# A change to a kernel

A Trainium2 kernel in raw Bass. Each change is traced through the code before it is run; then its result is given, and at the end why.

## The inputs

From the reference program:

~~~python
D_MODEL = 1024
BATCH = 1
SEQ = 256
DEPTH = 2
CHUNK = 64
N_EVEN = (DEPTH + 1) // 2
N_ODD = DEPTH // 2
D_POOL = D_MODEL // 2
N_POOL_GROUPS = 4
POOL_WINDOWS = (2, 4, 8, 16)
D_POOL_GROUP = D_POOL // N_POOL_GROUPS
D_CONV = D_MODEL - D_POOL
CONV_WIDTH = 31
D_EVEN_IN = D_POOL + 2 * D_CONV
HEAD_DIM = 64
D_ATTN = D_MODEL // 2
N_ATTN_HEADS = D_ATTN // HEAD_DIM
D_SC = D_MODEL - D_ATTN
SC_WIDTH = 3
Q_BLOCK = 128
D_ODD_IN = 3 * D_ATTN + N_ATTN_HEADS + 3 * D_SC
D_FF = 2816
N_EXPERTS = 8
TOP_K = 2
D_EXPERT = 3584
NORM_EPS = 1e-6
kernel_name = "hybrid_pool_conformer_fox_shortconv_moe"
_drawn_inputs = setup_inputs
def setup_inputs(seed: int = 0) -> dict:
    key = jax.random.key(seed)
    ks = iter(jax.random.split(key, 32))
    def nrm(shape, scale):
        return jax.random.normal(next(ks), shape, jnp.float32) * scale
    def gain(shape):
        return 1.0 + nrm(shape, 0.05)
    E, O = N_EVEN, N_ODD
    head_offsets = jnp.linspace(1.0, 4.0, N_ATTN_HEADS, dtype=jnp.float32)
    return {
        "x": nrm((BATCH, SEQ, D_MODEL), 1.0),
        "ev_norm_mix": gain((E, D_MODEL)),
        "ev_w_in": nrm((E, D_MODEL, D_EVEN_IN), D_MODEL ** -0.5),
        "pool_w": nrm((E, N_POOL_GROUPS, D_POOL_GROUP, D_POOL_GROUP), D_POOL_GROUP ** -0.5),
        "pool_scale": gain((E, D_POOL)),
        "conv_dw_w": nrm((E, CONV_WIDTH, D_CONV), CONV_WIDTH ** -0.5),
        "conv_dw_b": nrm((E, D_CONV), 0.02),
        "conv_ln_g": gain((E, D_CONV)),
        "conv_ln_b": nrm((E, D_CONV), 0.02),
        "ev_w_out": nrm((E, D_POOL + D_CONV, D_MODEL), (D_POOL + D_CONV) ** -0.5),
        "ev_norm_ffn": gain((E, D_MODEL)),
        "ffn_w_gate": nrm((E, D_MODEL, D_FF), D_MODEL ** -0.5),
        "ffn_w_up": nrm((E, D_MODEL, D_FF), D_MODEL ** -0.5),
        "ffn_w_down": nrm((E, D_FF, D_MODEL), D_FF ** -0.5),
        "od_norm_mix": gain((O, D_MODEL)),
        "od_w_in": nrm((O, D_MODEL, D_ODD_IN), D_MODEL ** -0.5),
        "forget_bias": head_offsets[None, :] + nrm((O, N_ATTN_HEADS), 0.1),
        "q_norm_g": gain((O, HEAD_DIM)),
        "k_norm_g": gain((O, HEAD_DIM)),
        "sc_conv_w": nrm((O, SC_WIDTH, D_SC), SC_WIDTH ** -0.5),
        "od_w_out": nrm((O, D_ATTN + D_SC, D_MODEL), (D_ATTN + D_SC) ** -0.5),
        "od_norm_ffn": gain((O, D_MODEL)),
        "router_w": nrm((O, D_MODEL, N_EXPERTS), D_MODEL ** -0.5),
        "router_b": nrm((O, N_EXPERTS), 0.01),
        "moe_w_gate": nrm((O, N_EXPERTS, D_MODEL, D_EXPERT), D_MODEL ** -0.5),
        "moe_w_up": nrm((O, N_EXPERTS, D_MODEL, D_EXPERT), D_MODEL ** -0.5),
        "moe_w_down": nrm((O, N_EXPERTS, D_EXPERT, D_MODEL), D_EXPERT ** -0.5),
    }
def setup_inputs(seed=0):
    import zlib
    import numpy as np
    out = dict(_drawn_inputs(seed))
    spreads = {}
    factors = {'conv_ln_b': 3.723, 'q_norm_g': 4.146, 'k_norm_g': 4.582, 'router_b': 3.09}
    for name, (base, spread) in spreads.items():
        noise = np.random.default_rng([zlib.crc32(name.encode()), seed]).standard_normal(out[name].shape)
        drawn = base * np.exp(spread * noise) if base else spread * noise
        out[name] = __import__('jax').numpy.asarray(drawn.astype(out[name].dtype))
    for name, factor in factors.items():
        out[name] = (out[name] * factor).astype(out[name].dtype)
    return out
~~~

## The kernel

This version passes the check below. Parts that the changes do not touch are left out, as marked.

~~~python
from contextlib import ExitStack
import concourse.bass as bass
from concourse import mybir
F32 = mybir.dt.float32
F32R = mybir.dt.float32r
I32 = mybir.dt.int32
ALU = mybir.AluOpType
ACT = mybir.ActivationFunctionType
AX = mybir.AxisListType
P = 128
UNIT = 2048
RING = 14
HALF = UNIT // 2
SPLITS = 4
AHEAD = 3
EPS = 1e-6
WINDOWS = (2, 4, 8, 16)
NEG = -1.0e30
def build_trunk(nc, a, out):
    T, D = a["x"].shape[1:]
    TT, DT = T // P, D // P
    C = a["pool_scale"].shape[1]
    CT = C // P
    TAPS = a["conv_dw_w"].shape[1]
    STAPS = a["sc_conv_w"].shape[1]
    F = a["ffn_w_gate"].shape[2]
    NH = a["forget_bias"].shape[1]
    HD = a["q_norm_g"].shape[1]
    NE = a["router_w"].shape[2]
    FE = a["moe_w_gate"].shape[3]
    PADC, PADS, PADP = TAPS - 1, STAPS - 1, max(WINDOWS) - 1
    FB = F // 256
    EB = FE // 512
    def cols_unit(w, c0):
        return w[:, c0:c0 + 256].rearrange("(k p) n -> p k n", p=P), DT, 256
    def half_unit(w, k0, c0):
        return w[k0 * P:(k0 + 4) * P, c0:c0 + 512].rearrange("(k p) n -> p k n", p=P), 4, 512
    def rows_unit(w, k0):
        return w[k0 * P:(k0 + 2) * P, :].rearrange("(k p) n -> p k n", p=P), 2, D
# ... lines 40 to 42 left out
    E_IN = 0
    E_OUT = len(units)
    units += [rows_unit(a["ev_w_out"][0], 2 * m) for m in range(DT // 2)]
    FFN = len(units)
# ... lines 47 to 56 left out
    O_IN = len(units)
# ... lines 58 to 61 left out
    O_Q, O_K, O_V, O_SX, O_SC, O_SB = O_IN, O_IN + 2, O_IN + 4, O_IN + 6, O_IN + 8, O_IN + 10
    O_OUT = len(units)
    units += [rows_unit(a["od_w_out"][0], 2 * m) for m in range(DT // 2)]
    MOE = len(units)
# ... lines 66 to 78 left out
    with ExitStack() as ctx:
        def sb(name, shape, dt=F32):
            return ctx.enter_context(nc.sbuf_tensor(name, shape, dt))
        def sem(name):
            return ctx.enter_context(nc.semaphore(name))
        FR = 64 + NH
        HR = 32 + 2 * NH
# ... lines 86 to 105 left out
        PTAPS, DIAGS = 12, 8
        VTAPS = TAPS - PTAPS
        UW = T + PTAPS - 1
        diag_hi, diag_lo = (x[:, :, :].rearrange("p a b -> p (a b)").rearrange("p (g n) -> p g n", n=P) for x in (hhi, hlo))
        def u_part(lo, j):
            if j < 3:
                return (xlo if lo else xhi)[:, CT:, :].rearrange("p c t -> p (c t)")[:, j * UW:(j + 1) * UW]
            return wflo[:, :, :].rearrange("p k r -> p (k r)")[:, lo * UW:(lo + 1) * UW]
        ARENA = 6152
        arena = sb("arena", [P, ARENA])
        class Phase:
            def __init__(self):
                self.at = 0
            def take(self, *dims):
                n = 1
                for x in dims:
                    n *= x
                flat = arena[:, self.at:self.at + n]
                self.at += n
                assert self.at <= ARENA
                if len(dims) == 1:
                    return flat
                if len(dims) == 2:
                    return flat.rearrange("p (a b) -> p a b", a=dims[0])
                return flat.rearrange("p (a b c) -> p a b c", a=dims[0], b=dims[1])
# ... lines 131 to 155 left out
        hrT = moe.take(DT, T)
# ... lines 157 to 173 left out
        before = sb("before", [P, P])
        identw = sb("identw", [P, 3 * P], F32R)
        causal = sb("causal", [P, 3 * P], F32R)
        pick = sb("pick", [FR, NH], F32R)
        eps = sb("eps", [P, 1])
        iota = sb("iota", [P, T])
        qkg = sb("qkg", [P, 2])
        fb = sb("fb", [FR, 1])
        wf = sb("wf", [P, DT, NH])
        rms_qk = sb("rms_qk", [P, TT, 2 * NH])
        rq = sb("rq", [P, TT, HR])
        wr = sb("wr", [P, DT, NE])
        rb = sb("rb", [P, NE])
        rmax = sb("rmax", [P, 2 * NH, 4])
        idx = sb("idx", [P, TT, 8], mybir.dt.uint32)
        pos = sb("pos", [P, TT, 2 * NE + 1])
        comb = sb("comb", [P, TT, 2 * NE + 1])
        gslot = sb("gslot", [P, 1])
        cnt = sb("cnt", [P, 2])
        over = sb("over", [P, 1], I32)
        bank = [ctx.enter_context(nc.psum_tensor(f"bank{i}", [P, 512], F32)) for i in range(8)]
# ... lines 195 to 211 left out
        normed_ready = sem("normed_ready")
        turned = sem("turned")
# ... lines 214 to 278 left out
        hr_lo = sem("hr_lo")
        hr_hi = sem("hr_hi")
        logits_done = sem("logits_done")
        r_step = sem("r_step")
# ... lines 283 to 298 left out
        ylo_ready = sem("ylo_ready")
        scattered = sem("scattered")
        added = sem("added")
        out_ready = sem("out_ready")
        out_stored = sem("out_stored")
        rows, n = {}, 0
        for name, k in (("ev_norm_mix", DT), ("ev_norm_ffn", DT), ("od_norm_mix", DT),
                        ("pool_scale", CT), ("conv_dw_b", CT), ("conv_ln_g", CT), ("conv_ln_b", CT)):
            rows[name] = (n, k)
            n += k
        SCW = n
        NV = n + STAPS * CT
        ND = TAPS * CT
        def col(name, k):
            i = rows[name][0] + k
            return vcol[:, i:i + 1]
        norms = ("ev_norm_mix", "ev_norm_ffn", "od_norm_mix")
        VECTORS, SMALL = 16 * (len(rows) + 2), 16 * (8 + FR // NH)
        def view(u, k):
            return ring[:, u % RING, :].rearrange("p (k n) -> p k n", k=k)
        def half_shape(u):
            k = (units[u] if u < MOE else (None, (4 if expert_units[(u - MOE) % PER][2] is not None else 2)))[1]
            return (DT, P) if k == DT else (k // 2, UNIT // k)
        def raw_half(u, h):
            k, n_ = half_shape(u)
            if k == DT:
                return view(u, DT)[:, :, h * P:(h + 1) * P]
            return ring[:, u % RING, h * HALF:(h + 1) * HALF].rearrange("p (k n) -> p k n", k=k)
        def split_half(part, u, h):
            return part[:, (2 * u + h) % SPLITS, :].rearrange("p (k n) -> p k n", k=half_shape(u)[0])
        SHORT_BANKS = (7, 0, 1, 7)
        LOADS_PER = 16 * (PER // RING)
        ROUTER_STEPS = 2 + 2 * TT + 1
        def split_hi(eng, x, i=None):
            u, h = x // 2, x % 2
            if h == 0:
                eng.wait_ge(loaded[u % RING], 16 * (u // RING + 1) + (0 if i is None else i * LOADS_PER))
            if x >= SPLITS:
                eng.wait_ge(half_done, x - SPLITS + 1 + (0 if i is None else i * 2 * PER))
            eng.activation(split_half(whi, u, h), raw_half(u, h), ACT.Copy).then_inc(hi_ready, 1)
        def split_lo(eng, x, i=None):
            u, h = x // 2, x % 2
            eng.wait_ge(hi_ready, x + 1 + (0 if i is None else i * 2 * PER))
            eng.tensor_tensor(split_half(wlo, u, h), raw_half(u, h), split_half(whi, u, h).bitcast(F32),
                              ALU.subtract).then_inc(lo_ready, 1)
        def run(eng, expert):
            with eng.Fori(0, NE - 1) as i:
                expert(i, False)
            eng.wait_ge(over_ready, 1)
            more = eng.value_load(over[0:1, 0:1], min_val=0, max_val=1)
            with eng.If(more == 1):
                with eng.Fori(NE - 1, 2 * NE - 1) as i:
                    expert(i, False)
                expert(2 * NE - 1, True)
            with eng.Else():
                expert(NE - 1, True)
# ... lines 355 to 376 left out
            def load_expert(i, e, j):
                name, k0, c0 = expert_units[j]
                u = MOE + j
                if c0 is None:
                    src = a[name][0][e, k0 * P:(k0 + 2) * P, :].rearrange("(k p) n -> p k n", p=P)
                else:
                    src = a[name][0][e, k0 * P:(k0 + 4) * P, c0:c0 + 512].rearrange("(k p) n -> p k n", p=P)
                sp.wait_ge(lo_ready, i * (2 * PER) + 2 * (u - RING + 1))
                sp.dma_start(view(u, 2 if c0 is None else 4), src).then_inc(loaded[u % RING], 16)
# ... lines 386 to 398 left out
        def _(pool):
            n = [0]
            def chain(ins):
                n[0] += 1
                ins.then_inc(pool_const, 1)
                pool.wait_ge(pool_const, n[0])
# ... lines 405 to 427 left out
            for r in range(P // HD):
                pool.memset(headmean[r * HD:(r + 1) * HD, r:r + 1], 1.0 / HD).then_inc(consts, 1)
                pool.wait_ge(consts, 4 + r)
            pool.wait_ge(turned, 4)
            pool.memset(xpad, 0.0).then_inc(consts, 1)
            m = [0]
            def step(ins):
                m[0] += 1
                ins.then_inc(pool_step, 1)
                pool.wait_ge(pool_step, m[0])
            L = PADP + T
# ... lines 439 to 445 left out
            for g in range(CT):
# ... lines 447 to 449 left out
                pool.wait_ge(pooled_ready, g + 1)
            pool.wait_ge(half_done, 2 * O_IN)
            pool.memset(wfhi.bitcast(F32), 0.0).then_inc(wide_ready, 1)
            pool.memset(wflo[:, :, :].bitcast(F32), 0.0).then_inc(wide_ready, 1)
# ... lines 454 to 459 left out
        def _(s):
            cursor = [0]
            def splits_to(n_):
                while cursor[0] < n_:
                    split_hi(s, cursor[0])
                    cursor[0] += 1
            def after_half(n_):
                splits_to(n_ + AHEAD)
                s.wait_ge(half_done, n_)
            def squares(k):
                for t in range(TT):
                    if k:
                        s.wait_ge(resid_ready, 4 * (k - 1) + 2 * t + 2)
                    s.activation(normed[:, t, :], resid[:, t, :], ACT.Square, accum_out=ss[:, k, t:t + 1]).then_inc(sq_done, 1)
                s.wait_ge(sq_done, TT * (k + 1))
                s.activation(ss[:, k, :], ss[:, k, :], ACT.Sqrt, bias=eps[:, 0:1], scale=1.0 / D).then_inc(rms_ready, 1)
            def gain(k):
                for d in range(DT):
                    if d % 2 == 0:
                        s.wait_ge(turned, 4 * k + d // 2 + 1)
                    s.activation(xhi[:, d, :], bank[d // 2][:, (d % 2) * T:(d % 2 + 1) * T], ACT.Copy,
                                 scale=col(norms[k], d)).then_inc(xhi_ready, 1)
            s.wait_ge(pool_const, 1)
            s.wait_ge(x_loaded, 16)
# ... lines 484 to 486 left out
            gain(0)
            s.activation(dround[:, :], dcol[:, 0:ND], ACT.Copy).then_inc(dround_ready, 1)
            def diagonals(n0, n1):
                for n_ in range(n0, n1):
                    i = (VTAPS + n_ % PTAPS) * CT + n_ // PTAPS
                    if n_ >= DIAGS:
                        s.wait_ge(tap_done, n_ - DIAGS + 1)
                    s.activation(diag_hi[:, n_ % DIAGS, :], ident[:, :], ACT.Copy, scale=dcol[:, i:i + 1]).then_inc(diag_ready, 1)
                    s.activation(diag_lo[:, n_ % DIAGS, :], ident[:, :], ACT.Copy, scale=drest[:, i:i + 1]).then_inc(diag_ready, 1)
            s.wait_ge(drest_ready, 1)
            for j in range(2):
# ... lines 498 to 501 left out
            for j in range(2):
                after_half(2 * (E_IN + 5 + j))
                if j == 1:
                    s.wait_ge(u_ready, 2)
                    for c in range(CT):
                        s.activation(u_part(0, c), upad[:, c, VTAPS:], ACT.Copy).then_inc(uhi_ready, 1)
                s.activation(xpad[:, 2 * j:2 * j + 2, PADP:], bank[j][:, :].rearrange("p (c t) -> p c t", c=2),
                             ACT.Copy).then_inc(xpad_ready, 1)
            splits_to(2 * E_OUT + SPLITS)
            diagonals(DIAGS, CT * PTAPS)
            for g in range(CT):
                s.wait_ge(poolmix_done, g // 2 + 1)
                s.activation(xhi[:, g, :], bank[2 + g // 2][:, (g % 2) * T:(g % 2 + 1) * T], ACT.Copy,
                             scale=col("pool_scale", g)).then_inc(xhi_ready, 1)
            for j in range(CT):
                s.wait_ge(xc_ready, j + 1)
                s.activation(csq[:, j, :], cacc[:, j, :], ACT.Square).then_inc(csq_ready, 1)
            splits_to(2 * E_OUT + SPLITS + 2)
            s.wait_ge(cvar_done, 1)
            s.activation(crms[:, 0, :], bank[5][:, 0:T], ACT.Sqrt, bias=eps[:, 0:1]).then_inc(crms_ready, 1)
            splits_to(2 * E_OUT + SPLITS + 3)
            for j in range(CT):
                s.wait_ge(cn_ready, j + 1)
                s.activation(csq[:, j, :], cacc[:, j, :], ACT.Silu, bias=col("conv_ln_b", j),
                             scale=col("conv_ln_g", j)).then_inc(cout_ready, 1)
                s.wait_ge(cout_ready, j + 1)
                s.activation(xhi[:, CT + j, :], csq[:, j, :], ACT.Copy).then_inc(xhi_ready, 1)
            splits_to(2 * FFN)
            squares(1)
            splits_to(2 * FFN + SPLITS)
            gain(1)
            for j in range(FB):
                after_half(2 * (ffn_gate[j] + 1))
                if j >= 2:
                    s.wait_ge(hid_ready, j - 1)
                s.activation(gated[:, j % 2, :], bank[4 + j % 2][:, :], ACT.Silu).then_inc(silu_ready, 1)
                splits_to(2 * (ffn_up[j] + 1) + AHEAD)
                s.wait_ge(hid_ready, j + 1)
                if j >= 2:
                    s.wait_ge(half_done, 2 * (ffn_down[j - 2] + 1))
                s.activation(hhi[:, j % 2, :], hidden[:, j % 2, :], ACT.Copy).then_inc(hhi_ready, 1)
            splits_to(2 * O_IN)
            squares(2)
            splits_to(2 * O_IN + SPLITS)
            s.wait_ge(small_loaded, SMALL)
            s.wait_ge(wide_ready, 1)
            for r in (0, 64):
                s.activation(wfhi[:, :, r:r + NH], wf[:, :, :], ACT.Copy).then_inc(wf_hi, 1)
            gain(2)
            s.wait_ge(f_step, 2)
            s.activation(fl[0:FR, 2, :], fl[0:FR, 1, :], ACT.Exp, scale=-1.0).then_inc(f_act, 1)
            s.wait_ge(f_act, 1)
            s.activation(fl[0:FR, 3, :], fl[0:FR, 2, :], ACT.Ln, bias=1.0).then_inc(f_act, 1)
            for m in range(4):
                after_half(2 * (O_Q + m + 1))
                s.activation(qsq[:, m, :], bank[4 + m][:, :], ACT.Square).then_inc(qsq_ready, 1)
            splits_to(2 * (O_V + 1) + AHEAD)
            s.wait_ge(qms_done, 1)
            s.activation(rms_qk[:, :, :], bank[2][:, 0:TT * 2 * NH].rearrange("p (t n) -> p t n", t=TT), ACT.Sqrt,
                         bias=eps[:, 0:1]).then_inc(qrms_ready, 1)
            s.wait_ge(rq_turned, 1)
            s.activation(rqT, bank[3][0:HR, 0:T], ACT.Copy).then_inc(rqhi_ready, 1)
            after_half(2 * (O_V + 2))
            for t in range(TT):
                s.activation(v[:, t, :], bank[t][:, :], ACT.Copy).then_inc(v_ready, 1)
            for j in range(2):
                after_half(2 * (O_SX + j + 1))
                s.wait_ge(qk_ready, j + 1)
                s.activation(sxs[:, 2 * j:2 * j + 2, :], bank[j][:, :].rearrange("p (c t) -> p c t", c=2),
                             ACT.Copy).then_inc(sx_copied, 1)
            def attention_hi(i):
                h, q = i // 2, i % 2
                r = (h % 2) * HD
                s.wait_ge(o_done, i + 1)
                s.activation(ohi[r:r + HD, h // 2, q * P:(q + 1) * P], bank[2 + i % 2][r:r + HD, 0:P],
                             ACT.Copy).then_inc(o_hi, 1)
            def short_part(j):
                s.wait_ge(short_ready, j + 1)
                s.activation(xhi[:, CT + j, :], sacc[:, j, :], ACT.Copy).then_inc(short_hi, 1)
            for i in range(2 * NH + 2):
                if i < 2 * NH:
                    nk = (i % 2 + 1) * P
                    s.wait_ge(max_ready, i + 1)
                    s.activation(probs[:, i % 2, 0:nk], bank[4 + i % 2][:, 0:nk], ACT.Exp, bias=rmax[:, i, 1:2],
                                 accum_out=rmax[:, i, 2:3]).then_inc(exp_ready, 1)
                if i >= 2:
                    attention_hi(i - 2)
                splits_to(2 * O_SC + i // 2 + AHEAD)
            s.dma_start(grow, a["od_norm_ffn"][0:1, :].to_broadcast([P, D])).then_inc(grow_loaded, 16)
            splits_to(2 * O_OUT + SPLITS)
            s.wait_ge(half_done, 2 * O_OUT)
            for j in range(CT):
                short_part(j)
            splits_to(2 * MOE)
            squares(3)
            for b in (2, 3):
                s.wait_ge(turned, 12 + b + 1)
                s.activation(hrT[:, 2 * b:2 * b + 2, :], bank[b][:, :].rearrange("p (c t) -> p c t", c=2),
                             ACT.Copy).then_inc(hr_hi, 1)
            s.wait_ge(r_step, ROUTER_STEPS)
            s.activation(lg[:, :, 10, 1], lg[:, :, 10, 0], ACT.Exp).then_inc(r_exp, 1)
            splits_to(2 * MOE + AHEAD)
            def gathered_hi(k):
                for h in range(2):
                    s.wait_ge(gathered, 2 * k + h + 1)
                    s.activation(xhi[:, 4 * h:4 * h + 4, 0:P], bank[(7, 1)[h]][:, :].rearrange("p (c t) -> p c t", c=4),
                                 ACT.Copy).then_inc(ehi_ready, 1)
            gathered_hi(0)
            def expert(i, last):
                mine = [2 * MOE + AHEAD]
                def more(n_):
                    while mine[0] < min(2 * MOE + n_, 2 * (MOE + PER) + (0 if last else AHEAD)):
                        split_hi(s, mine[0], i)
                        mine[0] += 1
                def after(n_):
                    more(n_ + AHEAD)
                    s.wait_ge(half_done, i * (2 * PER) + 2 * MOE + n_)
                for c in range(EB + 1):
                    if c < EB:
# ... lines 621 to 623 left out
                    if c >= 1:
                        if c == EB:
                            more(2 * (moe_down[c - 2] + 2) + AHEAD)
                        s.wait_ge(ehidT_done, 1 + i * EB + c)
                        s.activation(hhi[:, (c - 1) % 2, :], bank[6][:, :], ACT.Copy).then_inc(ehidT_hi, 1)
                if not last:
                    gathered_hi(i + 1)
                after(2 * PER)
                s.wait_ge(dispT_ready, 2 * i + 2)
                for h in range(2):
                    s.activation(yhi[:, h, :, :], bank[4 + h][:, :].rearrange("p (c n) -> p c n", c=4), ACT.Copy,
                                 scale=gslot[:, 0:1]).then_inc(yhi_ready, 1)
            run(s, expert)
        @block.tensor
        def _(pe):
            def product(dst, lhs, rhs, start, stop):
                pe.matmul(dst, lhs[0], rhs[0], start=start, stop=False)
                pe.matmul(dst, lhs[0], rhs[1], start=False, stop=False)
                return pe.matmul(dst, lhs[1], rhs[0], start=False, stop=stop)
            def halves(u, i=None):
                for h in range(2):
                    x = 2 * u + h
                    pe.wait_ge(lo_ready, x + 1 + (0 if i is None else i * 2 * PER))
                    yield h, split_half(whi, u, h), split_half(wlo, u, h)
            def cols_half(u, c, wh, wl, b, tiles_before=None):
                for k in range(DT):
                    if tiles_before is not None:
                        pe.wait_ge(xlo_ready, tiles_before + k + 1)
                    mm = product(bank[b][:, c * T:(c + 1) * T], (wh[:, k, :], wl[:, k, :]),
                                 (xhi[:, k, :], xlo[:, k, :]), k == 0, k == DT - 1)
                mm.then_inc(half_done, 1)
            def cols_product(u, b, tiles_before=None):
                for c, wh, wl in halves(u):
                    cols_half(u, c, wh, wl, b, tiles_before if c == 0 else None)
            def rows_product(u, lhs, first, last):
                for k, wh, wl in halves(u):
                    for t in range(TT):
                        for h in range(2):
                            cols = slice(h * 512, (h + 1) * 512)
                            mm = product(bank[2 * t + h][:, :], lhs(k, t), (wh[:, 0, cols], wl[:, 0, cols]),
                                         first and k == 0, last and k == 1)
                            if last and k == 1 and (t, h) != (TT - 1, 1):
                                mm.then_inc(sum_done, 1)
                    mm.then_inc(half_done, 1)
            def turn(k):
                for b in range(4):
                    for c in range(2):
                        for t in range(TT):
                            d = 2 * b + c
                            if d == 0:
                                pe.wait_ge(normed_ready, TT * (k if k < 3 else 4) + t + 1)
                            mm = pe.transpose(bank[b][:, c * T + t * P:c * T + (t + 1) * P],
                                              normed[:, t, d * P:(d + 1) * P], ident[:, :])
                    mm.then_inc(turned, 1)
            def out_product(u0, ms, tiles_before=None, source=(xhi, xlo)):
                for m in ms:
                    if tiles_before is not None:
                        pe.wait_ge(xlo_ready, tiles_before + 2 * m + 2)
                    rows_product(u0 + m, lambda k, t: tuple(x[:, 2 * m + k, t * P:(t + 1) * P] for x in source),
                                 m == 0, m == DT // 2 - 1)
# ... lines 684 to 741 left out
            def v_half(u, h, wh, wl):
                for k in range(2):
                    for t in range(TT):
                        kk = 4 * u + 2 * h + k
                        mm = product(bank[t][:, :], tuple(x[:, kk, t * P:(t + 1) * P] for x in (xhi, xlo)),
                                     (wh[:, k, :], wl[:, k, :]), kk == 0, kk == DT - 1)
                mm.then_inc(half_done, 1)
# ... lines 749 to 766 left out
            def spread_rq(m):
                if m >= 2:
                    pe.wait_ge(qk_ready, m - 1)
                for c in range(2):
                    mm = pe.matmul(bank[2 + m % 2][:, c * T:(c + 1) * T], heads[:, (2 * m + c) * P:(2 * m + c + 1) * P], rqT,
                                   start=True, stop=True)
                mm.then_inc(spread, 1)
# ... lines 774 to 784 left out
            def scores(i):
# ... lines 786 to 795 left out
                pe.matmul(b[:, 0:T], fsum[:, q * P:(q + 1) * P], w.to_broadcast([FR, T]), start=False, stop=False)
                pe.matmul(b[:, 0:T], w.to_broadcast([FR, P]), fneg[:, 0:T], start=False, stop=True).then_inc(score_done, 1)
            def turn_probs(i):
                nk = (i % 2 + 1) * P
                pe.wait_ge(p_ready, i + 1)
                if i >= 1:
                    pe.wait_ge(pT_ready, i)
                for c in range(nk // P):
                    mm = pe.transpose(bank[6][:, c * P:(c + 1) * P], probs[:, i % 2, c * P:(c + 1) * P], ident[:, :])
                mm.then_inc(pT_done, 1)
            def attend(i):
                h, q = i // 2, i % 2
                r = (h % 2) * HD
                pe.wait_ge(pT_ready, i + 1)
                if i >= 2:
                    pe.wait_ge(o_lo, i - 1)
                for c in range(q + 1):
                    mm = pe.matmul(bank[2 + i % 2][r:r + HD, 0:P], v[:, c, h * HD:(h + 1) * HD],
                                   probsT[:, i % 2, c * P:(c + 1) * P], start=(c == 0), stop=(c == q))
                mm.then_inc(o_done, 1)
# ... lines 816 to 830 left out
                    attend(i - 2)
            pe.wait_ge(o_lo, 2 * NH)
            out_product(O_OUT, range(CT // 2), source=(ohi, olo))
            pe.wait_ge(short_lo, CT)
            out_product(O_OUT, range(CT // 2, DT // 2))
            turn(3)
            pe.wait_ge(hr_lo, 2)
            pe.wait_ge(hr_hi, 2)
            for t in range(TT):
                for k in range(DT):
                    mm = pe.matmul(bank[4 + t][:, 0:NE], hrT[:, k, t * P:(t + 1) * P], wr[:, k, :],
                                   start=(k == 0), stop=(k == DT - 1))
                mm.then_inc(logits_done, 1)
            pe.wait_ge(mask_ready, 1)
            pe.matmul(bank[6][:, 0:NE], before[:, :], lg[:, 0, 8, :], start=True, stop=True).then_inc(count_done, 1)
            pe.matmul(bank[7][:, 0:NE], ones[:, 0:P], lg[:, 0, 8, :], start=True, stop=False)
            pe.matmul(bank[7][:, 0:NE], before[:, :], lg[:, 1, 8, :], start=False, stop=True).then_inc(count_done, 1)
            pe.matmul(bank[5][:, 0:NE], ones[:, 0:P], lg[:, 0, 8, :], start=True, stop=False)
            pe.matmul(bank[5][:, 0:NE], ones[:, 0:P], lg[:, 1, 8, :], start=False, stop=True).then_inc(count_done, 1)
            def gather(k):
                pe.wait_ge(disp_ready, 2 * k + 2)
                for h in range(2):
                    for c in range(4):
                        for t in range(TT):
                            d = 4 * h + c
                            mm = pe.matmul(bank[(7, 1)[h]][:, c * P:(c + 1) * P], normed[:, t, d * P:(d + 1) * P],
                                           disp[:, t, :], start=(t == 0), stop=(t == TT - 1))
                    mm.then_inc(gathered, 1)
            gather(0)
            for free in (dispT_done, ehidT_done):
                pe.sem_inc(free, 1)
            def expert(i, last):
                def up_product(j, b):
                    for g in range(2):
                        for h, wh, wl in halves(MOE + j + g, i):
                            for k in range(2):
                                kk = 4 * g + 2 * h + k
                                mm = product(bank[b][:, :], (xhi[:, kk, 0:P], xlo[:, kk, 0:P]),
                                             (wh[:, k, :], wl[:, k, :]), kk == 0, kk == DT - 1)
                            mm.then_inc(half_done, 1)
# ... lines 871 to 912 left out
                for h in range(2):
                    pe.wait_ge(ylo_ready, 1 + i * 2 + h + 1)
                    for t in range(TT):
                        b = bank[(1, 3, 6, 7)[2 * h + t]]
                        pe.matmul(b[:, :], dispT[:, t, :], yhi[:, h, :, :], start=True, stop=False)
                        pe.matmul(b[:, :], dispT[:, t, :], ylo[:, h, :, :], start=False,
                                  stop=True).then_inc(scattered, 1)
            run(pe, expert)
        @block.vector
        def _(d):
            cursor = [0]
            def splits_to(n_):
                while cursor[0] < n_:
                    split_lo(d, cursor[0])
                    cursor[0] += 1
            def after_half(n_):
                splits_to(n_ + AHEAD)
                d.wait_ge(half_done, n_)
# ... lines 931 to 940 left out
            def normalize(k):
                d.wait_ge(rms_ready, k + 1)
                d.reciprocal(rstd[:, k, :], ss[:, k, :]).then_inc(rstd_ready, 1)
                d.wait_ge(rstd_ready, k + 1)
                for t in range(TT):
                    d.tensor_scalar(normed[:, t, :], resid[:, t, :], rstd[:, k, t:t + 1], None, ALU.mult).then_inc(normed_ready, 1)
            def scaled_lo(dst, src, scale, hi):
                return d.scalar_tensor_tensor(out=dst, in0=src, scalar=scale, in1=hi.bitcast(F32), op0=ALU.mult,
                                              op1=ALU.subtract)
            def gain(k):
                for n_ in range(DT):
                    if n_ % 2 == 0:
                        d.wait_ge(xhi_ready, DT * (k if k == 0 else k + 1) + n_ + 2)
                    scaled_lo(xlo[:, n_, :], bank[n_ // 2][:, (n_ % 2) * T:(n_ % 2 + 1) * T], col(norms[k], n_),
                              xhi[:, n_, :]).then_inc(xlo_ready, 1)
            sums = [0]
            def residual(u):
                splits_to(2 * u)
                for t in range(TT):
                    for h in range(2):
                        if (t, h) != (TT - 1, 1):
                            sums[0] += 1
                            d.wait_ge(sum_done, sums[0])
                        else:
                            d.wait_ge(half_done, 2 * u)
                        r = resid[:, t, h * 512:(h + 1) * 512]
                        d.tensor_tensor(r, r, bank[2 * t + h][:, :], ALU.add).then_inc(resid_ready, 1)
# ... lines 968 to 974 left out
            def tap(s_, j):
                w = dcol[:, s_ * CT + j:s_ * CT + j + 1]
                src = upad[:, j, s_:s_ + T]
                if s_ == 0:
                    ins = d.tensor_scalar(cacc[:, j, :], src, w, col("conv_dw_b", j), ALU.mult, ALU.add)
                else:
                    d.wait_ge(conv_step, (j // 2) * 2 * VTAPS + (s_ - 1) * 2 + j % 2 + 1)
                    ins = d.scalar_tensor_tensor(out=cacc[:, j, :], in0=src, scalar=w, in1=cacc[:, j, :],
                                                 op0=ALU.mult, op1=ALU.add)
                ins.then_inc(conv_step, 1)
            d.wait_ge(consts, 1)
            for j in range(2):
                splits_to(2 * (E_IN + 2 * j + 2) + AHEAD)
                d.wait_ge(sig_ready, j + 1)
                d.tensor_tensor(upad[:, 2 * j:2 * j + 2, PADC:], bank[4 + 2 * j][:, :].rearrange("p (c t) -> p c t", c=2),
                                sig[:, j, :].rearrange("p (c t) -> p c t", c=2), ALU.mult).then_inc(u_ready, 1)
                d.wait_ge(u_ready, j + 1)
                for s_ in range(8 * j, VTAPS if j else 8):
# ... lines 993 to 1005 left out
            def add_taps(g):
                d.wait_ge(tap_done, (2 * g + 2) * PTAPS)
                d.wait_ge(conv_step, (g + 1) * 2 * VTAPS)
                r = cacc[:, 2 * g:2 * g + 2, :]
                d.tensor_tensor(r, r, bank[6 + g][:, :].rearrange("p (c t) -> p c t", c=2), ALU.add).then_inc(conv_ready, 1)
# ... lines 1011 to 1025 left out
            for j in range(CT):
                d.wait_ge(xc_ready, j + 1)
                d.wait_ge(csq_ready, j + 1)
                d.tensor_tensor(cacc[:, j, :], cacc[:, j, :], crms[:, 1, :], ALU.mult).then_inc(cn_ready, 1)
            for j in range(CT):
                d.wait_ge(xhi_ready, DT + CT + j + 1)
                d.tensor_tensor(xlo[:, CT + j, :], csq[:, j, :], xhi[:, CT + j, :].bitcast(F32), ALU.subtract).then_inc(xlo_ready, 1)
            splits_to(2 * FFN)
            residual(FFN)
            normalize(1)
            splits_to(2 * FFN + SPLITS)
            gain(1)
            for j in range(FB):
                splits_to(2 * (ffn_gate[j] + 1) + AHEAD)
                after_half(2 * (ffn_up[j] + 1))
                d.wait_ge(silu_ready, j + 1)
                if j >= 2:
                    d.wait_ge(hhi_ready, j - 1)
                d.tensor_tensor(hidden[:, j % 2, :], gated[:, j % 2, :], bank[6 + j % 2][:, :], ALU.mult).then_inc(hid_ready, 1)
                if j >= 2:
                    d.wait_ge(half_done, 2 * (ffn_down[j - 2] + 1))
# ... lines 1047 to 1063 left out
            d.wait_ge(f_step, 1)
            d.scalar_tensor_tensor(out=az, in0=z, scalar=-1.0, in1=z, op0=ALU.mult, op1=ALU.max).then_inc(f_step, 1)
            d.wait_ge(f_act, 2)
            d.scalar_tensor_tensor(out=z, in0=z, scalar=0.0, in1=lse, op0=ALU.min, op1=ALU.subtract).then_inc(f_step, 1)
            d.wait_ge(f_step, 3)
            d.tensor_tensor_scan(F_, ones[0:FR, :], z, 0.0, ALU.mult, ALU.add).then_inc(f_ready, 1)
            d.wait_ge(f_ready, 1)
            d.tensor_copy(fsum, F_).then_inc(f_ready, 1)
            d.wait_ge(f_ready, 2)
            d.tensor_tensor(fsum[64:FR, :], F_[64:FR, :], fsum[64:FR, :].bitcast(F32), ALU.subtract).then_inc(f_ready, 1)
            d.wait_ge(f_ready, 3)
            d.tensor_scalar(fneg, fsum.bitcast(F32), -1.0, None, ALU.mult).then_inc(f_ready, 1)
            d.tensor_scalar(qkg[:, 0:1], qkg[:, 0:1], float(HD) ** -0.5, None, ALU.mult).then_inc(f_ready, 1)
            splits_to(2 * (O_V + 1) + AHEAD)
            d.wait_ge(qrms_ready, 1)
# ... lines 1079 to 1096 left out
            def short_in(j):
                d.wait_ge(half_done, 2 * (O_SC + j + 1))
                d.wait_ge(sx_copied, j + 1)
                d.tensor_tensor(spad[:, 2 * j:2 * j + 2, PADS:],
                                bank[SHORT_BANKS[j]][:, :].rearrange("p (c t) -> p c t", c=2),
                                sxs[:, 2 * j:2 * j + 2, :], ALU.mult).then_inc(z_ready, 1)
            short = [(s_, 2 * g + j) for g in range(2) for s_ in range(STAPS) for j in range(2)]
            def short_count(s_, j):
                return short.index((s_, j)) + 1
            def short_tap(s_, j):
                w = vcol[:, SCW + s_ * CT + j:SCW + s_ * CT + j + 1]
                src = spad[:, j, s_:s_ + T]
                if s_ == 0:
                    d.wait_ge(z_ready, j // 2 + 2)
                    ins = d.tensor_scalar(sacc[:, j, :], src, w, None, ALU.mult)
                else:
                    d.wait_ge(s_step, short_count(s_ - 1, j))
                    ins = d.scalar_tensor_tensor(out=sacc[:, j, :], in0=src, scalar=w, in1=sacc[:, j, :],
                                                 op0=ALU.mult, op1=ALU.add)
                ins.then_inc(s_step, 1)
            def short_gate(j):
                d.wait_ge(half_done, 2 * (O_SB + j // 2 + 1))
                d.wait_ge(s_step, short_count(STAPS - 1, j))
                d.tensor_tensor(sacc[:, j, :], sacc[:, j, :],
                                bank[SHORT_BANKS[2 + j // 2]][:, (j % 2) * T:(j % 2 + 1) * T],
                                ALU.mult).then_inc(short_ready, 1)
            def short_rest(j):
                d.wait_ge(short_hi, j + 1)
                d.tensor_tensor(xlo[:, CT + j, :], sacc[:, j, :], xhi[:, CT + j, :].bitcast(F32),
                                ALU.subtract).then_inc(short_lo, 1)
            def softmax_max(i):
                nk = (i % 2 + 1) * P
                d.wait_ge(score_done, i + 1)
                d.tensor_reduce(rmax[:, i, 0:1], bank[4 + i % 2][:, 0:nk], AX.X, ALU.max).then_inc(max_step, 1)
                d.wait_ge(max_step, i + 1)
                d.tensor_scalar(rmax[:, i, 1:2], rmax[:, i, 0:1], -1.0, None, ALU.mult).then_inc(max_ready, 1)
            def softmax_norm(i):
                nk = (i % 2 + 1) * P
                d.wait_ge(exp_ready, i + 1)
                d.reciprocal(rmax[:, i, 3:4], rmax[:, i, 2:3]).then_inc(p_step, 1)
                d.wait_ge(p_step, i + 1)
                d.tensor_scalar(probs[:, i % 2, 0:nk], probs[:, i % 2, 0:nk], rmax[:, i, 3:4], None,
                                ALU.mult).then_inc(p_ready, 1)
            def copy_pT(i):
                nk = (i % 2 + 1) * P
                d.wait_ge(pT_done, i + 1)
                d.tensor_copy(probsT[:, i % 2, 0:nk], bank[6][:, 0:nk]).then_inc(pT_ready, 1)
            def attention_lo(i):
                h, q = i // 2, i % 2
                r = (h % 2) * HD
                d.wait_ge(o_hi, i + 1)
                d.tensor_tensor(olo[r:r + HD, h // 2, q * P:(q + 1) * P], bank[2 + i % 2][r:r + HD, 0:P],
                                ohi[r:r + HD, h // 2, q * P:(q + 1) * P].bitcast(F32), ALU.subtract).then_inc(o_lo, 1)
# ... lines 1150 to 1167 left out
                splits_to(2 * O_SC + i // 2 + AHEAD)
            splits_to(2 * O_OUT + SPLITS)
            for j in range(CT):
                short_rest(j)
            residual(MOE)
            normalize(3)
            d.wait_ge(grow_loaded, 16)
            for t in range(TT):
                d.wait_ge(normed_ready, 6 + t + 1)
                d.tensor_tensor(normed[:, t, :], normed[:, t, :], grow, ALU.mult).then_inc(normed_ready, 1)
            for b in (0, 1):
                d.wait_ge(turned, 12 + b + 1)
                d.tensor_copy(hrT[:, 2 * b:2 * b + 2, :], bank[b][:, :].rearrange("p (c t) -> p c t", c=2)).then_inc(hr_lo, 1)
            r = [0]
            def chain(ins):
                r[0] += 1
                ins.then_inc(r_step, 1)
                d.wait_ge(r_step, r[0])
            chain(d.memset(pos[:, :, 2 * NE:], -1.0))
# ... lines 1187 to 1217 left out
            def dispatch(k):
                for t in range(TT):
                    d.tensor_scalar(disp[:, t, :], iota[:, 0:P], pos[:, t, bass.ds(k, 1)], None,
                                    ALU.is_equal).then_inc(disp_ready, 1)
            def gathered_lo(k):
                for h in range(2):
                    d.wait_ge(ehi_ready, 2 * k + h + 1)
                    d.tensor_tensor(xlo[:, 4 * h:4 * h + 4, 0:P], bank[(7, 1)[h]][:, :].rearrange("p (c t) -> p c t", c=4),
                                    xhi[:, 4 * h:4 * h + 4, 0:P].bitcast(F32), ALU.subtract).then_inc(elo_ready, 1)
# ... lines 1227 to 1236 left out
                def more(n_):
                    while mine[0] < min(2 * MOE + n_, 2 * (MOE + PER) + (0 if last else AHEAD)):
                        split_lo(d, mine[0], i)
                        mine[0] += 1
                def after(n_):
                    more(n_ + AHEAD)
                    d.wait_ge(half_done, i * (2 * PER) + 2 * MOE + n_)
# ... lines 1244 to 1277 left out
def kernel(**inputs):
# ... lines 1279 to 1284 left out
    for name, value in inputs.items():
        value = np.ascontiguousarray(value)
        arrays[f"in_{name}"] = value
        args[name] = nc.dram_tensor(f"in_{name}", value.shape, mybir.dt.from_np(value.dtype), kind="ExternalInput").ap()
    shape = inputs["x"].shape
    result = nc.dram_tensor("out_x", shape, F32, kind="ExternalOutput").ap()
# ... lines 1291 to 1294 left out
~~~

## The check

Each version is built for the chip and then run in the instruction-level simulator with its race detector on. The run must end, and the outputs must be finite and agree with the reference within bounds. A version can fail by a data race, a semaphore race, a deadlock, NaN or inf, wrong values, a read of memory that it has not written, or a refusal by the build. The simulator fills memory that was never written with NaN and refuses most reads of bytes that still belong to an earlier tile. The race detector takes semaphore waits and drains, with what follows from them, as order. Queue order serves between TensorE's matmuls and transposes, except in the row-tile case below; on another engine it does not order a compute instruction's write after an earlier compute instruction's read, whatever the distance. It also counts as data races, when nothing orders them, two engines on one PSUM bank and 32-partition quadrant, reads included; two matmuls from different row tiles of one tiling mode into one bank and quadrant; and two Pool instructions in which different Q7 cores both read or both write the same 16 partitions, the cores being counted from each operand's start partition. A wait on an engine's compute instruction covers its earlier compute instructions. Most reads of SBUF or PSUM bytes last written under another tensor's name are refused, padding included.

## Change 1, to the kernel above

~~~diff
--- before.py
+++ after.py
@@ -184,6 +184,7 @@
         rq = sb("rq", [P, TT, HR])
         wr = sb("wr", [P, DT, NE])
         rb = sb("rb", [P, NE])
+        unused = sb("unused", [P, 8])
         rmax = sb("rmax", [P, 2 * NH, 4])
         idx = sb("idx", [P, TT, 8], mybir.dt.uint32)
         pos = sb("pos", [P, TT, 2 * NE + 1])
@@ -302,7 +303,7 @@
         out_ready = sem("out_ready")
         out_stored = sem("out_stored")
         rows, n = {}, 0
-        for name, k in (("ev_norm_mix", DT), ("ev_norm_ffn", DT), ("od_norm_mix", DT),
+        for name, k in (("ev_norm_mix", DT), ("ev_norm_ffn", DT), ("od_norm_mix", DT), ("od_norm_ffn", DT),
                         ("pool_scale", CT), ("conv_dw_b", CT), ("conv_ln_g", CT), ("conv_ln_b", CT)):
             rows[name] = (n, k)
             n += k
@@ -326,6 +327,7 @@
             return ring[:, u % RING, h * HALF:(h + 1) * HALF].rearrange("p (k n) -> p k n", k=k)
         def split_half(part, u, h):
             return part[:, (2 * u + h) % SPLITS, :].rearrange("p (k n) -> p k n", k=half_shape(u)[0])
+        KEEP = (0, 28, 28, 36, 16)
         SHORT_BANKS = (7, 0, 1, 7)
         LOADS_PER = 16 * (PER // RING)
         ROUTER_STEPS = 2 + 2 * TT + 1
@@ -466,7 +468,12 @@
             def after_half(n_):
                 splits_to(n_ + AHEAD)
                 s.wait_ge(half_done, n_)
+            def table(func):
+                s.activation(unused[:, tables[0]:tables[0] + 1], eps[:, 0:1], func)
+                tables[0] += 1
+            tables = [0]
             def squares(k):
+                table(ACT.Sqrt)
                 for t in range(TT):
                     if k:
                         s.wait_ge(resid_ready, 4 * (k - 1) + 2 * t + 2)
@@ -513,6 +520,7 @@
                 s.wait_ge(poolmix_done, g // 2 + 1)
                 s.activation(xhi[:, g, :], bank[2 + g // 2][:, (g % 2) * T:(g % 2 + 1) * T], ACT.Copy,
                              scale=col("pool_scale", g)).then_inc(xhi_ready, 1)
+            table(ACT.Sqrt)
             for j in range(CT):
                 s.wait_ge(xc_ready, j + 1)
                 s.activation(csq[:, j, :], cacc[:, j, :], ACT.Square).then_inc(csq_ready, 1)
@@ -526,7 +534,7 @@
                              scale=col("conv_ln_g", j)).then_inc(cout_ready, 1)
                 s.wait_ge(cout_ready, j + 1)
                 s.activation(xhi[:, CT + j, :], csq[:, j, :], ACT.Copy).then_inc(xhi_ready, 1)
-            splits_to(2 * FFN)
+            splits_to(2 * FFN + 2)
             squares(1)
             splits_to(2 * FFN + SPLITS)
             gain(1)
@@ -540,7 +548,7 @@
                 if j >= 2:
                     s.wait_ge(half_done, 2 * (ffn_down[j - 2] + 1))
                 s.activation(hhi[:, j % 2, :], hidden[:, j % 2, :], ACT.Copy).then_inc(hhi_ready, 1)
-            splits_to(2 * O_IN)
+            splits_to(2 * O_IN + 2)
             squares(2)
             splits_to(2 * O_IN + SPLITS)
             s.wait_ge(small_loaded, SMALL)
@@ -552,6 +560,7 @@
             s.activation(fl[0:FR, 2, :], fl[0:FR, 1, :], ACT.Exp, scale=-1.0).then_inc(f_act, 1)
             s.wait_ge(f_act, 1)
             s.activation(fl[0:FR, 3, :], fl[0:FR, 2, :], ACT.Ln, bias=1.0).then_inc(f_act, 1)
+            table(ACT.Sqrt)
             for m in range(4):
                 after_half(2 * (O_Q + m + 1))
                 s.activation(qsq[:, m, :], bank[4 + m][:, :], ACT.Square).then_inc(qsq_ready, 1)
@@ -578,6 +587,7 @@
             def short_part(j):
                 s.wait_ge(short_ready, j + 1)
                 s.activation(xhi[:, CT + j, :], sacc[:, j, :], ACT.Copy).then_inc(short_hi, 1)
+            table(ACT.Exp)
             for i in range(2 * NH + 2):
                 if i < 2 * NH:
                     nk = (i % 2 + 1) * P
@@ -592,12 +602,13 @@
             s.wait_ge(half_done, 2 * O_OUT)
             for j in range(CT):
                 short_part(j)
-            splits_to(2 * MOE)
+            splits_to(2 * MOE + 2)
             squares(3)
-            for b in (2, 3):
-                s.wait_ge(turned, 12 + b + 1)
-                s.activation(hrT[:, 2 * b:2 * b + 2, :], bank[b][:, :].rearrange("p (c t) -> p c t", c=2),
-                             ACT.Copy).then_inc(hr_hi, 1)
+            for n_ in range(DT // 2, DT):
+                s.wait_ge(turned, 12 + n_ // 2 + 1)
+                s.activation(hrT[:, n_, :], bank[n_ // 2][:, (n_ % 2) * T:(n_ % 2 + 1) * T], ACT.Copy,
+                             scale=col("od_norm_ffn", n_)).then_inc(hr_hi, 1)
+            table(ACT.Exp)
             s.wait_ge(r_step, ROUTER_STEPS)
             s.activation(lg[:, :, 10, 1], lg[:, :, 10, 0], ACT.Exp).then_inc(r_exp, 1)
             splits_to(2 * MOE + AHEAD)
@@ -665,13 +676,18 @@
                             if last and k == 1 and (t, h) != (TT - 1, 1):
                                 mm.then_inc(sum_done, 1)
                     mm.then_inc(half_done, 1)
+            def keep_clock(n_, b=4):
+                for _ in range(n_):
+                    pe.matmul(bank[b][:, 0:T], identw[:, P:2 * P], identw[:, P:P + T], start=True, stop=True)
             def turn(k):
+                if k:
+                    keep_clock(KEEP[k])
                 for b in range(4):
                     for c in range(2):
                         for t in range(TT):
                             d = 2 * b + c
                             if d == 0:
-                                pe.wait_ge(normed_ready, TT * (k if k < 3 else 4) + t + 1)
+                                pe.wait_ge(normed_ready, TT * k + t + 1)
                             mm = pe.transpose(bank[b][:, c * T + t * P:c * T + (t + 1) * P],
                                               normed[:, t, d * P:(d + 1) * P], ident[:, :])
                     mm.then_inc(turned, 1)
@@ -834,13 +850,14 @@
             pe.wait_ge(short_lo, CT)
             out_product(O_OUT, range(CT // 2, DT // 2))
             turn(3)
-            pe.wait_ge(hr_lo, 2)
-            pe.wait_ge(hr_hi, 2)
             for t in range(TT):
                 for k in range(DT):
+                    if t == 0:
+                        pe.wait_ge(hr_lo if k < DT // 2 else hr_hi, k % (DT // 2) + 1)
                     mm = pe.matmul(bank[4 + t][:, 0:NE], hrT[:, k, t * P:(t + 1) * P], wr[:, k, :],
                                    start=(k == 0), stop=(k == DT - 1))
                 mm.then_inc(logits_done, 1)
+            keep_clock(KEEP[4], 6)
             pe.wait_ge(mask_ready, 1)
             pe.matmul(bank[6][:, 0:NE], before[:, :], lg[:, 0, 8, :], start=True, stop=True).then_inc(count_done, 1)
             pe.matmul(bank[7][:, 0:NE], ones[:, 0:P], lg[:, 0, 8, :], start=True, stop=False)
@@ -856,6 +873,7 @@
                             mm = pe.matmul(bank[(7, 1)[h]][:, c * P:(c + 1) * P], normed[:, t, d * P:(d + 1) * P],
                                            disp[:, t, :], start=(t == 0), stop=(t == TT - 1))
                     mm.then_inc(gathered, 1)
+            pe.wait_ge(normed_ready, TT * 5)
             gather(0)
             for free in (dispT_done, ehidT_done):
                 pe.sem_inc(free, 1)
@@ -955,7 +973,7 @@
                               xhi[:, n_, :]).then_inc(xlo_ready, 1)
             sums = [0]
             def residual(u):
-                splits_to(2 * u)
+                splits_to(2 * u + 2)
                 for t in range(TT):
                     for h in range(2):
                         if (t, h) != (TT - 1, 1):
@@ -1030,7 +1048,6 @@
             for j in range(CT):
                 d.wait_ge(xhi_ready, DT + CT + j + 1)
                 d.tensor_tensor(xlo[:, CT + j, :], csq[:, j, :], xhi[:, CT + j, :].bitcast(F32), ALU.subtract).then_inc(xlo_ready, 1)
-            splits_to(2 * FFN)
             residual(FFN)
             normalize(1)
             splits_to(2 * FFN + SPLITS)
@@ -1171,13 +1188,14 @@
                 short_rest(j)
             residual(MOE)
             normalize(3)
+            for n_ in range(DT // 2):
+                d.wait_ge(turned, 12 + n_ // 2 + 1)
+                d.tensor_scalar(hrT[:, n_, :], bank[n_ // 2][:, (n_ % 2) * T:(n_ % 2 + 1) * T], col("od_norm_ffn", n_),
+                                None, ALU.mult).then_inc(hr_lo, 1)
             d.wait_ge(grow_loaded, 16)
+            d.wait_ge(turned, 16)
             for t in range(TT):
-                d.wait_ge(normed_ready, 6 + t + 1)
                 d.tensor_tensor(normed[:, t, :], normed[:, t, :], grow, ALU.mult).then_inc(normed_ready, 1)
-            for b in (0, 1):
-                d.wait_ge(turned, 12 + b + 1)
-                d.tensor_copy(hrT[:, 2 * b:2 * b + 2, :], bank[b][:, :].rearrange("p (c t) -> p c t", c=2)).then_inc(hr_lo, 1)
             r = [0]
             def chain(ins):
                 r[0] += 1
~~~

### Trace

1. Hunks in order.
- `unused` [P, 8] F32 is added to SBUF.
- `rows` gains `("od_norm_ffn", DT)`. `n`, `SCW`, `NV` and `VECTORS` move.
- `KEEP` is a Python tuple.
- `table(func)` runs one ScalarE activation from `eps` into one column of `unused`. It is called in `squares`, before the conv squares, after `Ln`, before attention and before the router `Exp`.
- ScalarE `splits_to` at FFN, O_IN and MOE becomes two halves longer.
- The ScalarE `hrT` copies become four per-tile scaled copies on banks 2 and 3, so `hr_hi` reaches 4.
- `keep_clock` adds TensorE matmuls into bank 4 before turns 1 to 3, and into bank 6 after the logits.
- `turn(3)` waits on `normed_ready` 7 and 8 instead of 9 and 10.
- The logits wait per tile on `hr_lo`/`hr_hi`. `gather(0)` is preceded by `normed_ready` 10.
- VectorE `residual` splits to `2 * u + 2`, and one separate `splits_to(2 * FFN)` goes.
- VectorE `hrT` scaling (banks 0 and 1) now precedes the in-place multiply by `grow`, which waits for `turned` 16.

2. Columns of `rows`. Before: 3*8 + 4*4 = 40, so SCW = 40 and NV = 40 + 12 = 52. After: 48 and 60. `col("od_norm_ffn", 0)` is column 24, the last is 31, and `pool_scale` starts at 32. Every reader goes through `col` or `SCW`, so they move together, and `norms` still has three names. `VECTORS` becomes 16*(8 + 2) = 160. The allocation of `vcol` and the loop that loads the rows are left out. `NV` is computed after the printed allocations, and `dcol[:, 0:ND]` is sliced with ND = 124, which suggests full-width P buffers. 60 stays below 128. The visible lines agree; the hidden ones remain a small risk.

3. `table` indices. `squares` is called for k = 0, 1, 2, 3, giving four columns. The Sqrt before the conv squares, the Sqrt after `Ln`, the Exp before attention and the Exp before the router give four more. `tables[0]` ends at 8 and the last column written is 7, inside [P, 8]. `tables = [0]` is bound before any call. Nobody reads `unused`, so no write meets a read. The input `eps` is read after `s.wait_ge(pool_const, 1)`, the wait that already guards `bias=eps[:, 0:1]`; its writer is left out. No semaphore is moved. Square roots and exponentials of 1e-6 are finite.

4. Can the longer splits deadlock? With `residual(FFN)`, VectorE does halves up to x = 2*FFN+1. `split_lo` waits `hi_ready` 2*FFN+2. ScalarE's last `split_hi` there waits `half_done` x - 4 + 1 = 2*FFN - 2, so TensorE must finish halves through 2*FFN-3. Those need `lo_ready` 2*FFN-2, which VectorE gives earlier in its cursor, and `xlo` tiles that VectorE wrote before `residual`. ScalarE has issued all `xhi` tiles before `splits_to(2 * FFN + 2)`. The last TensorE half needs `lo_ready` 2*FFN, also earlier than the sum waits. No cycle. The removed `splits_to(2 * FFN)` is covered inside `residual`.

5. Same at O_IN and MOE. At O_IN, ScalarE has done every `hhi` copy before its splits; VectorE's part of that phase is partly left out. At MOE, ScalarE does `short_part` for all j first and VectorE does `short_rest` first, so `short_lo` reaches 4 and TensorE can finish O_OUT. Two MOE halves are below AHEAD = 3, so the later `splits_to(2 * MOE + AHEAD)` adds only one and `mine` still starts in the right place. Slot reuse holds: half x overwrites slot x % 4 only after `half_done` x-3.

6. Does `keep_clock` collide in bank 4? Before turn 1: bank 4's visible reader is the VectorE multiply into `upad` (j = 0); any statistic read there lies before the `xlo` tiles. The output product waits on `xlo_ready`, and a wait on VectorE covers its earlier instructions. Before turn 2: FB = 11, so j = 10 reads bank 4 on ScalarE for Silu. `hidden`, `hhi` and the down product follow, and TensorE has passed them. Before turn 3: the last bank 4 users are score i = 14, its maximum on VectorE and Exp on ScalarE. `pe.wait_ge(o_lo, 2 * NH)` follows both. ScalarE does not touch bank 4 again until the expert loop; VectorE reads it after the logits.

7. `keep_clock(KEEP[4], 6)`: bank 6 was last read by VectorE in `copy_pT`, before `o_lo` 16. The later count matmul is on TensorE, in queue order, with `start=True`, so it clears the bits and overwrites, as the Trainium skill's PSUM page states. The logits sit in banks 4 and 5, so VectorE's reading of them meets another bank.

8. Operands of `keep_clock`: `identw[:, P:2 * P]` is columns 128 to 255, and `identw[:, P:P + T]` is 128 to 383, the end of 3*P. Output 128 by 256 fp32 is 1 KiB, inside one bank. Both operands are F32R. Its writer is left out. If Pool writes it among its early constants, `pooled_ready` and the products behind it order it before turn 1. This is the least closed read.

9. `turn(3)` and `normed_ready`. Normalisations give 2, 4, 6, 8, and the multiplies give 9 and 10. k = 3 waits 6 + 1 and 6 + 2, exactly the fresh values. Old turns 0 to 2 are unchanged. All increments are VectorE's.

10. In-place multiply on `normed`: could it hit the transposes? `d.wait_ge(turned, 16)`: turns 0 to 3 give four each, so 16 means all reads are over. Its own read-after-write is ordered too: TensorE waited `normed_ready` 8 before `turned`, replacing the deleted waits. `gather(0)` reads `normed` after `normed_ready` 10. Closed.

11. `hrT`. VectorE n_ = 0, 1 wait `turned` 13 and n_ = 2, 3 wait 14, with banks 0, 0, 1, 1. ScalarE n_ = 4, 5 wait 15 and 6, 7 wait 16, with banks 2 and 3. A turn in progress writes a later bank than any read. TensorE waits k = 0..3 on `hr_lo` 1..4, then k = 4..7 on `hr_hi` 1..4; t = 1 follows. gather writes banks 7 and 1 after those waits. The value is (resid * rstd) * gain, the same product as before, with a gain for feature d on its partition, so routing and values hold.

12. One ordering changed: `hrT` is now written before `grow` is read. If `grow` shared arena bytes with `hrT`, this would corrupt it. The definition of `grow` is left out; takes from one Phase are disjoint. Residual risk.

13. Each wait still matches its increments and each moved access has an ordering line. The riskiest new access is the late write of `normed`, closed by `d.wait_ge(turned, 16)`. Remaining doubts are the unseen sizes of `vcol`, the writer of `identw` and the place of `grow`. The forecast is a pass.

Verdict before the run: it passes the check (chance of passing: 82 in 100).

### Result

The version passed the check.

## Why change 1 passed

A near version failed with a data race:

~~~text
PsumBankConflict: PSUM bank conflict (core 0): DVE READ(bank4) and the earlier PE WRITE(bank4) both use PSUM bank 4, partitions 0-31, and nothing orders them: the earlier instruction is PE instruction #2836 and engine DVE is only synchronized with PE instructions through #2820.
Prior Instruction I-6243 :  PE Matmult out=[dt.float32@bank4_set:[[512, 128], [1, 256]]] in=[dt.float32r@identw_set+128:[[384, 128], [1, 256]], dt.float32r@identw_set+128:[[384, 128], [1, 128]]] start_tensor_calc=True stop_tensor_calc=True tile_size=(128, 128) tile_position=(0, 0) 
[cut]
~~~

From that version to this one:

~~~diff
--- before.py
+++ after.py
@@ -535,5 +535,5 @@
                 s.wait_ge(cout_ready, j + 1)
                 s.activation(xhi[:, CT + j, :], csq[:, j, :], ACT.Copy).then_inc(xhi_ready, 1)
-            splits_to(2 * FFN)
+            splits_to(2 * FFN + 2)
             squares(1)
             splits_to(2 * FFN + SPLITS)
@@ -549,5 +549,5 @@
                     s.wait_ge(half_done, 2 * (ffn_down[j - 2] + 1))
                 s.activation(hhi[:, j % 2, :], hidden[:, j % 2, :], ACT.Copy).then_inc(hhi_ready, 1)
-            splits_to(2 * O_IN)
+            splits_to(2 * O_IN + 2)
             squares(2)
             splits_to(2 * O_IN + SPLITS)
@@ -603,5 +603,5 @@
             for j in range(CT):
                 short_part(j)
-            splits_to(2 * MOE)
+            splits_to(2 * MOE + 2)
             squares(3)
             for n_ in range(DT // 2, DT):
@@ -677,7 +677,7 @@
                                 mm.then_inc(sum_done, 1)
                     mm.then_inc(half_done, 1)
-            def keep_clock(n_):
+            def keep_clock(n_, b=4):
                 for _ in range(n_):
-                    pe.matmul(bank[4][:, 0:T], identw[:, P:2 * P], identw[:, P:P + T], start=True, stop=True)
+                    pe.matmul(bank[b][:, 0:T], identw[:, P:2 * P], identw[:, P:P + T], start=True, stop=True)
             def turn(k):
                 if k:
@@ -858,5 +858,5 @@
                                    start=(k == 0), stop=(k == DT - 1))
                 mm.then_inc(logits_done, 1)
-            keep_clock(KEEP[4])
+            keep_clock(KEEP[4], 6)
             pe.wait_ge(mask_ready, 1)
             pe.matmul(bank[6][:, 0:NE], before[:, :], lg[:, 0, 8, :], start=True, stop=True).then_inc(count_done, 1)
@@ -974,5 +974,5 @@
             sums = [0]
             def residual(u):
-                splits_to(2 * u)
+                splits_to(2 * u + 2)
                 for t in range(TT):
                     for h in range(2):
@@ -1049,5 +1049,4 @@
                 d.wait_ge(xhi_ready, DT + CT + j + 1)
                 d.tensor_tensor(xlo[:, CT + j, :], csq[:, j, :], xhi[:, CT + j, :].bitcast(F32), ALU.subtract).then_inc(xlo_ready, 1)
-            splits_to(2 * FFN)
             residual(FFN)
             normalize(1)
~~~

The tightest place is the row of filler matmuls after the logits. `mm.then_inc(logits_done, 1)` lets VectorE read the logits in `bank[4 + t]`, and nothing makes TensorE wait for that read before the fillers. The line that keeps this right is `keep_clock(KEEP[4], 6)`: the fillers go to bank 6. Its last earlier reader, `copy_pT`, is behind `pe.wait_ge(o_lo, 2 * NH)`, and the count matmul that follows overwrites it with `start=True` on the same queue.

The near version called `keep_clock(KEEP[4])`, which wrote `bank[4][:, 0:T]`. The message names the pair: a VectorE read of bank 4 and PE instruction #2836, a matmul of `identw` with `identw`, while VectorE is synchronized only through #2820. The gap is 16, which equals `KEEP[4]`; so #2820 is likely the last logits matmul and #2836 the last filler. The fillers' 256 columns also cover the 8 logits columns of bank 4, so the logits could be overwritten.

The rule is the checker's, stated in the message, and agrees with the Trainium skill's PSUM page: two engines on one bank and quadrant need an order between them. In the passing kernel before the change, no TensorE write to bank 4 came between the logits there and `pe.wait_ge(mask_ready, 1)`.

The trace in hindsight. The forecast was right. Step 7 decided it: fillers in bank 6, logits in banks 4 and 5, so the VectorE read "meets another bank". That is exactly what the near version got wrong. Recounted: 40 and 52 become 48 and 60, `VECTORS` is 160, eight `table` columns, `turned` 16, `normed_ready` 7 to 10.

Left-out lines carried step 2 (size of `vcol`, a guess), step 3 (writer of `eps`), step 5 (part of VectorE's work), step 7 (the VectorE read of the logits), step 8 (writer of `identw`) and step 12 (place of `grow`). The simulator pass settles these doubts for this build in the simulator; a chip was not run.

To carry over. When filler matmuls are added to a queue just after a matmul that signals a reader on another engine, check that their PSUM bank is neither the one being read then nor one with an earlier read still unordered.
